# A change to a kernel

A Trainium2 kernel in Tile. Each change is traced through the code before it is run; then its result is given, and at the end why.

## The inputs

From the reference program:

~~~python
D_MODEL = 1024
BATCH = 1
SEQ = 256
DEPTH = 2
HEAD_DIM = 64
RET_HEADS = 4
FOX_HEADS = 4
RWKV_HEADS = 4
RET_W = RET_HEADS * HEAD_DIM
FOX_W = FOX_HEADS * HEAD_DIM
RWKV_W = RWKV_HEADS * HEAD_DIM
RET_CHUNK = 128
FOX_BLOCK = 128
ROPE_BASE = 10000.0
DECAY_LORA = 64
AAA_LORA = 64
GATE_LORA = 128
N_BRANCH = 3
D_FF = -(-(8 * D_MODEL) // (3 * 256)) * 256
NORM_EPS = 1e-6
RET_GN_EPS = 1e-5
RWKV_GN_EPS = 64e-5
RET_COLS = 4 * RET_W
FOX_COLS = 3 * FOX_W + FOX_HEADS
RWKV_COLS = 3 * RWKV_W + DECAY_LORA + AAA_LORA + GATE_LORA
GATE_COLS = N_BRANCH * D_MODEL
IN_COLS = RET_COLS + FOX_COLS + RWKV_COLS + GATE_COLS
kernel_name = "hybrid_retention_fox_rwkv7_gated_block"
_drawn_inputs = setup_inputs
def setup_inputs(seed: int = 0) -> dict:
    key = jax.random.key(seed)
    ks = jax.random.split(key, 32)
    f32 = jnp.float32
    nrm = lambda k, shape, s: (jax.random.normal(k, shape, f32) * s)
    L, D = DEPTH, D_MODEL
    return {
        "x": nrm(ks[0], (BATCH, SEQ, D), 1.0),
        "mix_norm": 1.0 + nrm(ks[1], (L, D), 0.02),
        "w_in": nrm(ks[2], (L, D, IN_COLS), D ** -0.5),
        "ret_gn": 1.0 + nrm(ks[3], (L, RET_W), 0.02),
        "fox_q_norm": 1.0 + nrm(ks[4], (L, HEAD_DIM), 0.02),
        "fox_k_norm": 1.0 + nrm(ks[5], (L, HEAD_DIM), 0.02),
        "fox_f_bias": 2.0 + nrm(ks[6], (L, FOX_HEADS), 0.5),
        "rwkv_mu": jax.random.uniform(ks[7], (L, RWKV_COLS), f32),
        "rwkv_w0": nrm(ks[8], (L, RWKV_W), 0.5),
        "rwkv_w2": nrm(ks[9], (L, DECAY_LORA, RWKV_W), 0.1),
        "rwkv_a0": nrm(ks[10], (L, RWKV_W), 0.1),
        "rwkv_a2": nrm(ks[11], (L, AAA_LORA, RWKV_W), 0.1),
        "rwkv_g2": nrm(ks[12], (L, GATE_LORA, RWKV_W), GATE_LORA ** -0.5),
        "rwkv_k_k": 0.85 + nrm(ks[13], (L, RWKV_W), 0.02),
        "rwkv_k_a": 1.0 + nrm(ks[14], (L, RWKV_W), 0.02),
        "rwkv_r_k": nrm(ks[15], (L, RWKV_W), 0.1),
        "rwkv_gn": 1.0 + nrm(ks[16], (L, RWKV_W), 0.02),
        "p_ret": nrm(ks[17], (L, RET_W, D), RET_W ** -0.5),
        "p_fox": nrm(ks[18], (L, FOX_W, D), FOX_W ** -0.5),
        "p_rwkv": nrm(ks[19], (L, RWKV_W, D), RWKV_W ** -0.5),
        "w_out": nrm(ks[20], (L, D, D), D ** -0.5),
        "ffn_norm": 1.0 + nrm(ks[21], (L, D), 0.02),
        "w_gate_up": nrm(ks[22], (L, D, 2 * D_FF), D ** -0.5),
        "w_down": nrm(ks[23], (L, D_FF, D), D_FF ** -0.5),
    }
def setup_inputs(seed=0):
    import zlib
    import numpy as np
    out = dict(_drawn_inputs(seed))
    spreads = {}
    factors = {'ret_gn': 6.434,
     'fox_q_norm': 8.0,
     'fox_k_norm': 8.0,
     'rwkv_k_k': 64.0,
     'rwkv_k_a': 5.611,
     'rwkv_gn': 6.255,
     'ffn_norm': 4.565}
    for name, (base, spread) in spreads.items():
        noise = np.random.default_rng([zlib.crc32(name.encode()), seed]).standard_normal(out[name].shape)
        drawn = base * np.exp(spread * noise) if base else spread * noise
        out[name] = __import__('jax').numpy.asarray(drawn.astype(out[name].dtype))
    for name, factor in factors.items():
        out[name] = (out[name] * factor).astype(out[name].dtype)
    return out
~~~

## The kernel

This version passes the check below. Parts that the changes do not touch are left out, as marked.

~~~python
from contextlib import ExitStack
import numpy as np
import concourse.bass as bass
import concourse.tile as tile
from concourse import mybir
F32 = mybir.dt.float32
F32R = mybir.dt.float32r
AF = mybir.ActivationFunctionType
ALU = mybir.AluOpType
AX = mybir.AxisListType
P = 128
T = 256
DM = 1024
KT = DM // P
DEPTH = 2
HD = 64
DFF = 2816
FT = DFF // P
C = 64
NC = T // C
B = 32
# ... lines 22 to 27 stand in the diff
    d = {}
    d["ident"] = np.eye(P, dtype=f)
    d["bones"] = (p[:, None] // HD == p[None, :] // HD).astype(f)
    d["sel"] = (p[:, None] // HD == np.arange(2)[None, :]).astype(f)
    t = np.arange(T)
    d["tri"] = np.stack([(p[:, None] + P * s) <= t[None, :] for s in range(2)], 1).astype(f)
    half = HD // 2
    inv = (10000.0 ** (-np.arange(half, dtype=f) / half)).astype(f)
    ang = (t.astype(f)[None, :] * inv[p % half][:, None]).astype(f)
    d["cos"] = np.cos(ang).astype(f)
    d["sin"] = (np.sin(ang) * np.where(p % HD < half, -1.0, 1.0)[:, None]).astype(f)
    lg = np.log1p(-np.exp2(-5.0 - np.arange(4, dtype=np.float64)))
    dist = t[None, None, :] - p[:, None, None]
    m = np.where(dist >= 0, np.exp(lg[None, :, None] * np.maximum(dist, 0)), 0.0) * HD ** -0.5
    d["retmask"] = m.astype(f)
# ... lines 43 to 45 left out
    d["smask"] = np.broadcast_to((np.arange(2 * T) % C != 0).astype(f), (P, 2 * T))
    s = p % C
    tt = np.arange(C)
    d["gmask"] = np.concatenate([s[:, None] <= tt[None, :], s[:, None] < tt[None, :]], 1).astype(f)
    d["nmask"] = ((s[:, None] // Q % 2 == 0) & (tt[None, :] // Q == s[:, None] // Q + 1)).astype(f)
    cols = [1e-6, 1e-6 * 0.5, 1e-5 * 0.5, 64e-5 * 0.5, 1.0, 10 * np.log(2.0), 0.0]
    d["cc"] = np.broadcast_to(np.array(cols, f)[None, :], (P, len(cols)))
# ... lines 53 to 75 left out
def pack_inputs(inp, depth=DEPTH):
# ... lines 77 to 83 left out
    for l in range(depth):
        fb = np.broadcast_to(f["fox_f_bias"][l][None, :], (P, 4))
# ... lines 86 to 127 left out
class Kernel:
    def __init__(self, ctx, tc, d, depth=DEPTH, debug=None):
# ... lines 130 to 134 left out
        self.raw = e(tc.tile_pool(name="raw", bufs=2))
        self.spl = e(tc.tile_pool(name="spl", bufs=4))
        self.xp = e(tc.tile_pool(name="xp", bufs=4))
        self.ps = e(tc.tile_pool(name="ps", bufs=4, space=bass.MemoryType.PSUM))
# ... lines 139 to 142 left out
        pz = self.ps.tile([P, T], F32, tag="fr", bufs=1, name="pz")
# ... lines 144 to 149 left out
        w0 = self.raw.tile([P, 2080], F32, tag="raw", name=self.nm("raw"))
# ... lines 151 to 178 left out
    def nm(self, s):
        self.uid += 1
        return f"{s}_{self.uid}"
    def blocks(self, src, n, width=P, per=8):
        raw = self.raw.tile([P, 2080], F32, tag="raw", name=self.nm("raw"))
# ... lines 184 to 188 left out
    def piece(self, raw, s, m, width=P):
        nc = self.nc
        r = raw[:, s * width:(s + m) * width]
        hi = self.spl.tile([P, 1040], F32R, tag="whi", name=self.nm("whi"))
# ... lines 193 to 202 left out
    def gemm_pair(self, src, xs, w=None, tag="mm"):
        ps = self.ps.tile([P, 2, T], F32, tag=tag, bufs=4 if tag == "mm" else 2, name=self.nm("mm"))
# ... lines 205 to 213 left out
    def rsqrt(self, pool, tag, ss, scale, eps_half, shape, bufs=None):
# ... lines 215 to 218 left out
        nc.vector.tensor_scalar(out=z, in0=ss, scalar1=0.5 * scale, scalar2=eps_half, op0=ALU.mult, op1=ALU.add)
# ... lines 220 to 223 left out
        nc.vector.scalar_tensor_tensor(out=y, in0=u, scalar=1.5, in1=y, op0=ALU.add, op1=ALU.mult)
# ... lines 225 to 237 left out
    def norm(self, l, gname, raw=None):
# ... lines 239 to 254 left out
    def rstd(self, acc, natural):
        nc = self.nc
        for j in range(4):
# ... lines 258 to 260 left out
            else:
                sq = self.xp.tile([P, 2, T], F32, tag="sq", bufs=1, name=self.nm("sq"))
                nc.scalar.activation(sq, x, AF.Square)
                nc.vector.tensor_tensor(out=acc, in0=acc, in1=sq, op=ALU.add)
        tot = self.xp.tile([P, T], F32, tag="tot", bufs=1, name=self.nm("tot"))
        nc.vector.tensor_tensor(out=tot, in0=acc[:, 0, :], in1=acc[:, 1, :], op=ALU.add)
        pss = self.ps.tile([P, T], F32, tag="fr", bufs=1, name=self.nm("pss"))
# ... lines 268 to 284 left out
    def gemm_v(self, src, width, xs):
        ps = [self.ps.tile([P, width], F32, tag="mm", name=self.nm("mv")) for _ in range(2)]
        w = self.blocks(src, KT, width=width, per=4)
        for k in range(KT):
            for t in range(2):
                self.mm3n(ps[t], xs[k], w[k], slice(t * P, (t + 1) * P), k == 0, k == KT - 1)
        return ps
    def b2(self, ap):
        return ap.unsqueeze(1).broadcast_to([P, 2, T])
    def layer(self, l):
        tc, nc, d = self.tc, self.nc, self.d
        xs, acc, w = self.norm(l, "mixg", None if l else self.w0)
        with ExitStack() as st:
            e = st.enter_context
            self.big = e(tc.tile_pool(name="big", bufs=1))
            self.t2 = e(tc.tile_pool(name="t2", bufs=13))
            self.sm = e(tc.tile_pool(name="sm", bufs=1))
# ... lines 302 to 308 stand in the diff
                        nc.tensor.transpose(ps[:, i, t * P:(t + 1) * P], self.merged[0, j // 2, t][:, o:o + P], self.c["ident"])
                hi, lo = self.split(self.t2, ps, [P, 2, T], ("t2", "t2"), scale=0.5)
                mx += [(hi[:, i, :], lo[:, i, :]) for i in range(2)]
            for j in range(4):
                ps = self.gemm_pair(d["wo"][l, j], mx)
                x = self.xp.tile([P, 2, T], F32, tag="x", bufs=5, name=self.nm("x"))
                nc.vector.tensor_tensor(out=x, in0=self.xt[j], in1=ps, op=ALU.add)
                self.xt[j] = x
        self.ffn(l)
    def mixers(self, l, xs, acc, w):
        self.y = [None] * 3
        self.merged = []
        self.need = None
        ps = self.gemm_pair(self.d["win"][l, 0], xs, w, tag="rw")
        rstd, rn = self.rstd(acc, True)
        rw = self.rwkv_in(l, xs, rstd, ps)
        clock = {"gemm": 0.0, "rwkv": 0.0}
        run = {"gemm": self.gemms(l, xs, rstd, rn), "rwkv": self.rwkv(l, rw)}
        self.start = []
        def step(n):
            try:
                clock[n] += next(run[n])
            except StopIteration:
                del run[n], clock[n]
            for m, g in self.start:
                run[m], clock[m] = g, clock["gemm"]
            self.start = []
        while run:
            n = min(clock, key=clock.get)
            if n == "gemm" and self.need is not None and self.need in run:
                n = self.need
            step(n)
    def gemms(self, l, xs, rstd, rn):
        nc, d = self.nc, self.d
# ... lines 343 to 355 stand in the diff
        for b in (0, 1, 2):
            for c in range(2):
                ps = [self.ps.tile([P, 512], F32, tag="mm", name=self.nm("mg")) for _ in range(2)]
                for k0 in (0, 4):
                    w = self.blocks(d["wgate"][l, b, c, :, k0 * 512:(k0 + 4) * 512], 4, width=512, per=2)
# ... lines 361 to 367 stand in the diff
                    gates[b, c, t] = g
            if b == 0:
# ... lines 370 to 376 stand in the diff
                for c in range(2):
                    for t in range(2):
                        ps = self.ps.tile([P, 512], F32, tag="mm", name=self.nm("pp"))
                        for k in range(2):
                            self.mm3n(ps, (y[0][:, k, :], y[1][:, k, :]), w[2 * c + k], slice(t * P, (t + 1) * P), k == 0, k == 1)
                        g = gates[bb, c, t]
# ... lines 383 to 390 stand in the diff
        xs, acc, _ = self.norm(l, "ffng")
        hs = []
        with ExitStack() as st:
            e = st.enter_context
            hp = e(tc.tile_pool(name="hp", bufs=1))
            ft = e(tc.tile_pool(name="ft", bufs=3))
            for j in range(FT // 2):
                pg = self.gemm_pair(d["wg"][l, j, 0], xs)
                if j == 0:
                    rstd, _ = self.rstd(acc, False)
                pu = self.gemm_pair(d["wg"][l, j, 1], xs)
                t = ft.tile([P, 2, T], F32, tag="t", name=self.nm("t"))
                nc.vector.tensor_tensor(out=t, in0=pg, in1=self.b2(rstd), op=ALU.mult)
                nc.scalar.activation(t, t, AF.Silu)
# ... lines 405 to 408 left out
            for j in range(4):
# ... lines 410 to 413 left out
                nc.gpsimd.tensor_tensor(out=x, in0=self.xt[j], in1=t, op=ALU.add)
                self.xt[j] = x
    def t512(self, name, dt=F32):
        return self.t2.tile([P, 2, T], dt, tag="t2", name=self.nm(name))
    def rwkv_in(self, l, xs, rstd, ps):
        nc = self.nc
        rav = self.big.tile([P, 2 * NC, 3 * C], F32, tag="q6", bufs=1, name=self.nm("rav"))
# ... lines 421 to 425 left out
        def mix(j, pj, dd):
            for i in range(2):
                nc.vector.scalar_tensor_tensor(out=dst[j][:, i, :], in0=dd[:, i, :], scalar=self.prm(l, "mu", 2 * j + i),
                                               in1=pj[:, i, 1:], op0=ALU.mult, op1=ALU.add)
        last = None
        for j in range(4):
            if j:
                ps = self.gemm_pair(self.d["win"][l, j], xs, tag="rw" if j == 1 else "mm")
            pj = self.big.tile([P, 2, T + 1], F32, tag="pj", bufs=2, name=self.nm("pj"))
# ... lines 435 to 444 left out
    def ch(ap):
        return ap.rearrange("p a (c t) -> p (a c) t", t=C)
    def rwkv(self, l, rw):
        nc, c = self.nc, self.c
        r, k, v, wg, rav = rw
        big, sm = self.big, self.sm
        pt = lambda n: self.ps.tile([P, 2, T], F32, tag="rw", bufs=2, name=self.nm(n))
        ch = self.ch
        fl = lambda t: t.rearrange("p a t -> p (a t)")
        xw = sm.tile([P, T], F32, name="xw")
        nc.scalar.activation(xw[:64, :], wg[0:64, 0, :], AF.Tanh)
        sg = sm.tile([P, T], F32, name="sg")
        nc.scalar.activation(sg, wg[:, 1, :], AF.Tanh, scale=0.5)
        nc.vector.tensor_scalar(out=sg, in0=sg, scalar1=0.5, scalar2=0.5, op0=ALU.mult, op1=ALU.add)
# ... lines 459 to 464 stand in the diff
            nc.tensor.matmul(pa[:, i, :], w2a2[64:128, i * P:(i + 1) * P], wg[64:128, 0, :], start=True, stop=True)
        hb = sm.tile([P, 12], F32, name="hb")
        nc.gpsimd.tensor_scalar(out=hb[:, 0:4], in0=self.prm(l, "w0", 0, 4), scalar1=0.5, scalar2=None, op0=ALU.mult)
        nc.gpsimd.tensor_scalar(out=hb[:, 4:6], in0=self.prm(l, "ka", 0, 2), scalar1=0.5, scalar2=None, op0=ALU.mult)
        nc.gpsimd.tensor_scalar(out=hb[:, 6:8], in0=self.prm(l, "ka", 0, 2), scalar1=-0.5, scalar2=1.0, op0=ALU.mult, op1=ALU.add)
        tw, ta = self.t512("tw"), self.t512("ta")
        for i in range(2):
            nc.scalar.activation(tw[:, i, :], pw[:, i, :], AF.Tanh, scale=0.5, bias=hb[:, i:i + 1])
            nc.scalar.activation(ta[:, i, :], pa[:, i, :], AF.Tanh, scale=0.5, bias=hb[:, 2 + i:3 + i])
        pg = pt("pg")
        for i in range(2):
# ... lines 476 to 482 stand in the diff
        nc.sync.dma_start(smask, self.dc("smask"))
        nc.vector.tensor_tensor_scan(out=fl(sc), data0=fl(smask), data1=fl(tw), initial=0.0, op0=ALU.mult, op1=ALU.add)
        pp = big.tile([P, 2 * NC, C + 1], F32, name="pdec")
        nc.gpsimd.memset(pp[:, :, 0:1], 1.0)
# ... lines 487 to 497 stand in the diff
        nc.vector.tensor_scalar(out=m, in0=pss, scalar1=1e-24, scalar2=None, op0=ALU.max)
        nc.scalar.activation(y, m, AF.Ln, scale=float(2.0 ** 20))
        nc.scalar.activation(y, y, AF.Exp, scale=-0.5, bias=self.cc(5))
        nc.scalar.activation(u, y, AF.Square)
# ... lines 502 to 508 stand in the diff
        nc.vector.scalar_tensor_tensor(out=ka, in0=ta, scalar=1.0, in1=kkr, op0=ALU.add, op1=ALU.mult)
        nc.vector.scalar_tensor_tensor(out=bk[:, :, 0:C], in0=ch(ka), scalar=0.5, in1=ch(pinv), op0=ALU.mult, op1=ALU.mult)
        k2 = self.t512("k2")
        for i in range(2):
            nc.scalar.activation(k2[:, i, :], ta[:, i, :], AF.Identity, scale=hb[:, 4 + i:5 + i], bias=hb[:, 6 + i:7 + i])
        nc.vector.tensor_tensor(out=k2, in0=k2, in1=k, op=ALU.mult)
        nc.vector.tensor_tensor(out=bk[:, :, C:2 * C], in0=ch(k2), in1=ch(pinv), op=ALU.mult)
        nc.vector.tensor_tensor(out=rav[:, :, 0:C], in0=ch(r), in1=pp[:, :, 1:], op=ALU.mult)
        nc.gpsimd.tensor_copy(rav[:, :, 2 * C:], ch(v))
        rs = self.t2.tile([P, 2, NC, C], F32, tag="t2", name=self.nm("rs"))
        r4 = rav.rearrange("p (a c) x -> p a c x", a=2)
# ... lines 520 to 534 stand in the diff
        gg = big.tile([P, NU, 3 * C], F32, name="gg")
        for a in range(2):
            pg2 = [self.ps.tile([P, NC, 2 * C], F32, tag="rw", bufs=2, name=self.nm("pgm")) for _ in range(2)]
            for q in range(NC):
                for h in range(2):
                    nc.tensor.matmul(pg2[h][:, q, :], bk[hs[h], a * NC + q, :], rav[hs[h], a * NC + q, 0:2 * C],
                                     start=True, stop=True)
# ... lines 542 to 548 stand in the diff
            o = b * Q
            nc.sync.dma_start(d1[b].rearrange("u s t -> s u t"), gg[o:o + Q, :, 2 * C + o:2 * C + o + Q])
        lt = big.tile([P, Q, Q], F32, name="lt")
        for g4 in range(2):
            nc.sync.dma_start(lt[g4 * 64:(g4 + 1) * 64].rearrange("p s t -> p (s t)"), d1.rearrange("b u s t -> (b u) (s t)"))
        nc.gpsimd.memset(lt.rearrange("p s t -> p (s t)")[:, 0:Q * Q:Q + 1], 1.0)
        ti = big.tile([P, 8, Q], F32, name="ti")
        nc.sync.dma_start(ti, self.dc("tinit"))
        tt = big.tile([P, NU, C], F32, tag="q4", bufs=6, name=self.nm("tt"))
        nc.gpsimd.memset(tt[0:C], 0.0)
        nn = big.tile([P, NU, C], F32, name="nn")
        nc.gpsimd.tensor_tensor(out=nn[0:C], in0=gg[0:C, :, 2 * C:], in1=c["nmask"][0:C].unsqueeze(1).broadcast_to([C, NU, C]), op=ALU.mult)
        idn = c["ident"]
        ma = big.tile([P, NU, 2 * C], F32, tag="q8", bufs=2, name=self.nm("ma"))
        uw = big.tile([P, NU, 2 * C], F32, tag="q8", bufs=2, name=self.nm("uw"))
        for which in range(2):
            for a in range(2):
                us = slice(a * 2 * NC, (a + 1) * 2 * NC)
                ptr = self.ps.tile([P, 2 * NC, 64], F32, tag="rw", bufs=2, name=self.nm("ptr"))
                for q in range(NC):
                    src = bk[:, a * NC + q, :] if which else rav[:, a * NC + q, C:]
                    nc.tensor.transpose(ptr[:, 2 * q:2 * q + 2, :].rearrange("p h d -> p (h d)"), src, idn)
                if which:
                    nc.scalar.copy(gg[:, us, 0:C], ptr)
                else:
                    nc.scalar.copy(ma[0:64, us, C:], ptr[0:64])
                    mean = sm.tile([P, 2 * NC], F32, tag="mean", bufs=2, name=self.nm("mean"))
# ... lines 576 to 589 stand in the diff
            nc.vector.tensor_tensor(out=tmp[:, :, 0:n], in0=ti[:, :, 0:n],
# ... lines 591 to 604 stand in the diff
            nc.vector.transpose(dn[0:C], tt[0:C, us])
            px = self.ps.tile([P, 8, C], F32, tag="rw", bufs=2, name=self.nm("pn1"))
            for u in range(8):
                nc.tensor.matmul(px[0:C, u, :], nn[0:C, u0 + u, :], dn[0:C, u, :], start=True, stop=True)
            vn = self.t2.tile([P, 8, C], F32, tag="t2", name=self.nm("vn"))
            nc.scalar.copy(vn[0:C], px[0:C])
            px = self.ps.tile([P, 8, C], F32, tag="rw", bufs=2, name=self.nm("pn2"))
# ... lines 612 to 618 stand in the diff
        px = self.ps.tile([P, NU, B], F32, tag="rw", bufs=2, name=self.nm("px1"))
        for u in range(NU):
            nc.tensor.matmul(px[B:C, u, :], gg[0:B, u, 2 * C + B:], t1[0:B, u, :], start=True, stop=True, tile_position=(0, B))
        nc.scalar.copy(v1[B:C], px[B:C])
        px = self.ps.tile([P, NU, B], F32, tag="rw", bufs=2, name=self.nm("px2"))
# ... lines 624 to 636 stand in the diff
            for q in range(1, NC):
                for h in range(2):
                    u = unit(a, q, h)
                    nc.tensor.matmul(pa[hs[h], q - 1, :], uw[0:64, u, C:], gg[0:64, u, 0:2 * C], start=True, stop=True,
                                     tile_position=(0, h * 64))
# ... lines 642 to 648 stand in the diff
                pS = self.ps.tile([P, 64], F32, tag="rw", bufs=2, name=self.nm("pS"))
                for h in range(2):
                    u = unit(a, q, h)
                    nc.tensor.matmul(pS[hs[h], :], gg[:, u, 0:C], uw[:, u, 0:C], start=True, stop=q == 0,
                                     tile_position=(0, h * 64))
                    if q:
                        nc.tensor.matmul(pS[hs[h], :], ar[hs[h], a, q, 0:C], S[a][q - 1][hs[h], :], start=False, stop=True)
                ns = sm.tile([P, 64], F32, tag="S", bufs=2 * NC - 2, name=self.nm("S"))
                if q == 0:
                    nc.vector.tensor_copy(ns, pS)
                else:
# ... lines 660 to 666 stand in the diff
                for h in range(2):
                    u = unit(a, q, h)
                    nc.tensor.matmul(py[hs[h], a, q, :], uw[:, u, 0:C], gg[:, u, C:2 * C], start=True, stop=q == 0,
# ... lines 670 to 679 stand in the diff
        yn = self.t512("yn")
        for a in range(2):
            nc.vector.scalar_tensor_tensor(out=yn[:, a, :], in0=py[:, a].rearrange("p c t -> p (c t)"),
                                           scalar=self.prm(l, "rgn", a), in1=rsd[:, a, :], op0=ALU.mult, op1=ALU.mult)
        nc.vector.tensor_tensor(out=yn, in0=yn, in1=bon, op=ALU.add)
        nc.vector.tensor_tensor(out=yn, in0=yn, in1=g, op=ALU.mult)
        self.dbg("rwkv", l, yn)
        self.y[2] = self.split(self.t2, yn, [P, 2, T], ("t2", "t2"))
    def fox_in(self, l, xs, rstd, rn, got):
        nc = self.nc
        q, k = self.t512("fq"), self.t512("fk")
        for j, t in ((4, q), (5, k)):
            ps = self.win(l, j, xs)
            nc.vector.tensor_tensor(out=t, in0=ps, in1=self.b2(rstd), op=ALU.mult)
            yield
        pv = self.gemm_v(self.d["wv"][l, :, 0:KT * 260], 260, xs)
        v = self.t512("fv")
        z = self.sm.tile([P, 2, 4], F32, name="fz")
        for t in range(2):
            nc.scalar.activation(v[:, t, :], pv[t][:, 0:256], AF.Copy, scale=rn[:, t:t + 1])
            nc.vector.scalar_tensor_tensor(out=z[:, t, :], in0=pv[t][:, 256:260], scalar=rn[:, t:t + 1],
                                           in1=self.prm(l, "fb", 0, 4), op0=ALU.mult, op1=ALU.add)
        got += [q, k, v, z]
        yield
    def fox(self, l, fx):
        nc, c = self.nc, self.c
        q, k, v, z = fx
        big, sm = self.big, self.sm
        fl = lambda t: t.rearrange("p a t -> p (a t)")
        pt = lambda n, shape: self.ps.tile(shape, F32, tag="fr", bufs=1, name=self.nm(n))
        na, lf = sm.tile([P, 2, 4], F32, name="na"), sm.tile([P, 2, 4], F32, name="lf")
        nc.vector.scalar_tensor_tensor(out=na, in0=z, scalar=-1.0, in1=z, op0=ALU.mult, op1=ALU.min)
# ... lines 712 to 717 stand in the diff
        crow = sm.tile([4, T], F32, name="crow")
        nc.scalar.copy(crow, pc[0:4, :])
        dc = self.dr.tile([4, T], F32, name=f"dc_{l}")
        nc.sync.dma_start(dc, crow)
        ck = big.tile([P, 4, T], F32, tag="q4", bufs=6, name=self.nm("ck"))
        nc.sync.dma_start(ck.rearrange("p h t -> p (h t)"), dc.rearrange("h t -> (h t)").partition_broadcast(P))
        pq = pt("pcq", [P, 2, 4])
        nc.tensor.matmul(pq[:, 0, :], c["tri"][:, 0, 0:P], lf[:, 0, :], start=True, stop=True)
        nc.tensor.matmul(pq[:, 1, :], c["tri"][:, 0, P:T], lf[:, 0, :], start=True, stop=False)
# ... lines 727 to 735 stand in the diff
        gqk = sm.tile([P, 1], F32, name="gqk")
        nc.vector.tensor_tensor(out=gqk, in0=self.prm(l, "fq"), in1=self.prm(l, "fk"), op=ALU.mult)
        nc.vector.scalar_tensor_tensor(out=k, in0=k, scalar=gqk, in1=rk, op0=ALU.mult, op1=ALU.mult)
        sq2 = self.t512("fsq2")
        nc.scalar.activation(sq2, q, AF.Square)
        pn = pt("pn", [P, 2, 2, 2])
        for t in range(2):
            for a in range(2):
# ... lines 744 to 750 stand in the diff
            n = P * (t + 1)
            lg = big.tile([P, 4, T], F32, tag="q4", bufs=6, name=self.nm("lg"))
            for h in range(4):
                a, s = h // 2, slice((h % 2) * 64, (h % 2) * 64 + 64)
                pl = self.ps.tile([P, T], F32, tag="fr", bufs=1, name=self.nm("pl"))
                nc.tensor.matmul(pl[:, 0:n], q[s, a, t * P:(t + 1) * P], k[s, a, 0:n], start=True, stop=True)
                bias = self.sm.tile([P, T], F32, tag="fbias", bufs=2, name=self.nm("fbias"))
                nc.vector.scalar_tensor_tensor(out=bias[:, 0:n], in0=ck[:, h, 0:n], scalar=cq[:, t, h:h + 1],
                                               in1=c["foxmask"][:, T - n:T], op0=ALU.subtract, op1=ALU.add)
                nc.vector.scalar_tensor_tensor(out=lg[:, h, 0:n], in0=pl[:, 0:n], scalar=rq[:, t, a, h % 2:h % 2 + 1],
                                               in1=bias[:, 0:n], op0=ALU.mult, op1=ALU.subtract)
            nmx = sm.tile([P, 4], F32, tag="nmx", bufs=2, name=self.nm("nmx"))
            nc.vector.tensor_reduce(out=nmx, in_=lg[:, :, 0:n], axis=AX.X, op=ALU.max, negate=True)
            sums = sm.tile([P, 4], F32, tag="sums", bufs=2, name=self.nm("sums"))
            for h in range(4):
                nc.scalar.activation(lg[:, h, 0:n], lg[:, h, 0:n], AF.Exp, bias=nmx[:, h:h + 1], accum_out=sums[:, h:h + 1])
            rc = sm.tile([P, 4], F32, tag="rc", bufs=2, name=self.nm("rc"))
            nc.vector.reciprocal(rc, sums)
            for h in range(4):
                nc.vector.tensor_scalar(out=lg[:, h, 0:n], in0=lg[:, h, 0:n], scalar1=rc[:, h:h + 1], scalar2=None, op0=ALU.mult)
            for b in range(t + 1):
                px = self.ps.tile([P, 4, P], F32, tag="fr", bufs=1, name=self.nm("px"))
                for h in range(4):
                    nc.tensor.transpose(px[:, h, :], lg[:, h, b * P:(b + 1) * P], c["ident"])
                if b == 0:
# ... lines 776 to 782 stand in the diff
            vs = slice(h * 64, h * 64 + 64)
            nc.tensor.matmul(py[s, a, 0:P], v[:, 0, vs], pT0[:, h, 0:P], start=True, stop=True)
            nc.tensor.matmul(py[s, a, P:T], v[:, 0, vs], pT0[:, h, P:T], start=True, stop=False)
            nc.tensor.matmul(py[s, a, P:T], v[:, 1, vs], pT1[:, h, :], start=False, stop=True)
        self.dbg("fox", l, py)
        self.y[1] = self.split(self.t2, py, [P, 2, T], ("t2", "t2"))
    def ret_in(self, l, xs, rstd, rn, got):
        nc = self.nc
        qk = self.big.tile([P, 4, T], F32, tag="q4", bufs=6, name=self.nm("rqk"))
        for j in (6, 7):
            ps = self.win(l, j, xs)
            nc.vector.tensor_tensor(out=qk[:, 2 * (j - 6):2 * (j - 6) + 2, :], in0=ps, in1=self.b2(rstd), op=ALU.mult)
            yield
        g = self.t512("rg")
        ps = self.win(l, 8, xs)
        nc.vector.tensor_tensor(out=g, in0=ps, in1=self.b2(rstd), op=ALU.mult)
        yield
        pv = self.gemm_v(self.d["wv"][l, :, KT * 260:], 256, xs)
        v = self.t2.tile([P, 2, 4, 64], F32, tag="t2", name=self.nm("rv"))
        for t in range(2):
            nc.scalar.activation(v[:, t].rearrange("p h d -> p (h d)"), pv[t], AF.Copy, scale=rn[:, t:t + 1])
        got += [qk, g, v]
        yield
    def ret(self, l, rt):
        nc, c = self.nc, self.c
        qk, g, v = rt
        big, sm = self.big, self.sm
        fl = lambda t: t.rearrange("p a t -> p (a t)")
        b4 = lambda ap: ap.unsqueeze(1).broadcast_to([P, 4, T])
        sw = big.tile([P, 4, T], F32, tag="q4", bufs=6, name=self.nm("rsw"))
        for i in range(4):
            o = (i ^ 1) * 32
            nc.sync.dma_start(sw[i * 32:i * 32 + 32], qk[o:o + 32])
        cs = self.t512("cs")
        nc.sync.dma_start(cs[:, 0, :], self.dc("cos"))
        nc.sync.dma_start(cs[:, 1, :], self.dc("sin"))
# ... lines 819 to 825 stand in the diff
            nc.vector.scalar_tensor_tensor(out=v[:, t], in0=vm[:, t].unsqueeze(2).broadcast_to([P, 4, 64]),
                                           scalar=-1.0 / HD, in1=v[:, t], op0=ALU.mult, op1=ALU.add)
        sg = self.t512("rsg")
        nc.scalar.activation(sg, g, AF.Tanh, scale=0.5)
        nc.vector.scalar_tensor_tensor(out=g, in0=sg, scalar=1.0, in1=g, op0=ALU.add, op1=ALU.mult)
        gh = sm.tile([P, 2], F32, name="rgh")
        nc.gpsimd.tensor_scalar(out=gh, in0=self.prm(l, "retgn", 0, 2), scalar1=0.5, scalar2=None, op0=ALU.mult)
        sc = big.tile([P, 4, T], F32, tag="q4", bufs=6, name=self.nm("rsc"))
        sc1 = self.t2.tile([P, 4, P], F32, tag="t2", name=self.nm("rsc1"))
        rmask = big.tile([P, 4, T], F32, tag="q4", bufs=6, name=self.nm("rmask"))
        nc.sync.dma_start(rmask, self.dc("retmask"))
        for h in range(4):
            a, s = h // 2, slice((h % 2) * 64, (h % 2) * 64 + 64)
            ps = self.ps.tile([P, 384], F32, tag="fr", bufs=1, name=self.nm("psc"))
            nc.tensor.matmul(ps[:, 0:T], qk[s, 2 + a, 0:P], qk[s, a, :], start=True, stop=True)
# ... lines 841 to 857 stand in the diff
        for a in range(2):
            nc.vector.scalar_tensor_tensor(out=y[:, a, :], in0=y[:, a, :], scalar=gh[:, a:a + 1], in1=rs[:, a, :], op0=ALU.mult, op1=ALU.mult)
        nc.vector.tensor_tensor(out=y, in0=y, in1=g, op=ALU.mult)
        self.dbg("ret", l, y)
        self.y[0] = self.split(self.t2, y, [P, 2, T], ("t2", "t2"))
    def dbg(self, name, l, t):
        ap = self.debug.get((name, l))
        if ap is not None:
            o = self.t512("dbg")
            self.nc.vector.tensor_copy(o, t)
            self.nc.sync.dma_start(ap, o)
    def finish(self):
        for j in range(4):
            self.nc.sync.dma_start(self.d["out"][:, 2 * j:2 * j + 2, :], self.xt[j])
def build(tc, d, depth=DEPTH, debug=None):
# ... lines 873 to 892 left out
~~~

## The check

Each version is built for the chip and then run in the instruction-level simulator with its race detector on. The run must end, and the outputs must be finite and agree with the reference within bounds. A version can fail by a data race, a semaphore race, a deadlock, NaN or inf, wrong values, a read of memory that it has not written, or a refusal by the build. The simulator fills memory that was never written with NaN and refuses most reads of bytes that still belong to an earlier tile. Tile gives a tile its slot at its first write; tiles of one tag take their slots in the order in which the code first writes them, while other ready work may be reordered; a deadlock over slots is found when the kernel is built.

## Change 1, to the kernel above

~~~diff
--- before.py
+++ after.py
@@ -22,6 +22,7 @@
 Q = 16
 NEG = 1e30
 HALF_EXP = -0.5 * float(np.exp(-0.5))
+PACE = {'gemms0': 6.0, 'gemms1': 6.0, 'gemms2': 0.0, 'gemms3': 6.0, 'gemms4': 0.0, 'gemms5': 6.5, 'rwkv0': 4.0, 'rwkv1': 4.0, 'rwkv2': 4.0, 'rwkv3': 2.0, 'rwkv4': 8.0, 'rwkv5': 6.0, 'rwkv6': 1.0, 'rwkv7': 3.0, 'rwkv8': 6.0, 'rwkv9': 3.0, 'rwkv10': 3.0, 'rwkv11': 2.0, 'rwkv12': 6.0, 'rwkv13': 4.0, 'rwkv14': 4.0, 'rwkv15': 4.0, 'rwkv16': 3.0, 'rwkv17': 1.5, 'rwkv18': 2.0, 'rwkv19': 1.0, 'fox0': 4.0, 'fox1': 4.0, 'fox2': 1.0, 'fox3': 8.0, 'fox4': 10.0, 'ret0': 6.0, 'ret1': 3.0, 'ret2': 4.0, 'ret3': 1.0}
 def _consts():
     p = np.arange(P)
     f = np.float32
@@ -302,7 +303,7 @@
             self.mixers(l, xs, acc, w)
             mx = []
             for j in range(4):
-                ps = self.ps.tile([P, 2, T], F32, tag="mm", name=self.nm("pt"))
+                ps = self.ps.tile([P, 2, T], F32, tag="rw", bufs=2, name=self.nm("pt"))
                 for i in range(2):
                     o = (2 * j + i) % 4 * P
                     for t in range(2):
@@ -343,13 +344,13 @@
         fx = []
         self.need = None
         for _ in self.fox_in(l, xs, rstd, rn, fx):
-            yield 6.0
+            yield PACE["gemms0"]
         self.start.append(("fox", self.fox(l, fx)))
         rt = []
         for _ in self.ret_in(l, xs, rstd, rn, rt):
-            yield 6.0
+            yield PACE["gemms1"]
         self.start.append(("ret", self.ret(l, rt)))
-        yield 0.0
+        yield PACE["gemms2"]
         sc = self.sm.tile([P, 2], F32, name="gsc")
         nc.vector.tensor_scalar(out=sc, in0=rn, scalar1=0.5, scalar2=None, op0=ALU.mult)
         gates = {}
@@ -361,7 +362,7 @@
                     for k in range(4):
                         for t in range(2):
                             self.mm3n(ps[t], xs[k0 + k], w[k], slice(t * P, (t + 1) * P), k0 + k == 0, k0 + k == KT - 1)
-                    yield 6.0
+                    yield PACE["gemms3"]
                 for t in range(2):
                     g = self.big.tile([P, 512], F32, tag="gate", bufs=8, name=self.nm("gate"))
                     nc.scalar.activation(g, ps[t], AF.Tanh, scale=sc[:, t:t + 1])
@@ -370,7 +371,7 @@
                 continue
             for bb in ((0, 1) if b == 1 else (2,)):
                 self.need = ("ret", "fox", "rwkv")[bb]
-                yield 0.0
+                yield PACE["gemms4"]
                 self.need = None
                 y = self.y[bb]
                 w = self.blocks(d["pp"][l, bb], 4, width=512, per=2)
@@ -383,8 +384,8 @@
                         nc.vector.scalar_tensor_tensor(out=g, in0=g, scalar=1.0, in1=ps, op0=ALU.add, op1=ALU.mult)
                         if bb:
                             m = gates[0, c, t]
-                            nc.gpsimd.tensor_tensor(out=m, in0=m, in1=g, op=ALU.add)
-                yield 6.5
+                            (nc.vector if bb == 2 else nc.gpsimd).tensor_tensor(out=m, in0=m, in1=g, op=ALU.add)
+                yield PACE["gemms5"]
         self.merged = gates
     def ffn(self, l):
         tc, nc, d = self.tc, self.nc, self.d
@@ -459,6 +460,7 @@
         lora = self.t512("lora")
         nc.sync.dma_start(fl(lora), self.d["par"][l, :, P_RES:])
         w2a2, g2 = lora[:, 0, :], lora[:, 1, :]
+        yield PACE["rwkv0"]
         pw, pa = pt("pw"), pt("pa")
         for i in range(2):
             nc.tensor.matmul(pw[:, i, :], w2a2[0:64, i * P:(i + 1) * P], xw[0:64, :], start=True, stop=True)
@@ -476,7 +478,7 @@
             nc.tensor.matmul(pg[:, i, :], g2[:, i * P:(i + 1) * P], sg, start=True, stop=True)
         g = self.t512("g")
         nc.scalar.copy(g, pg)
-        yield 4.0
+        yield PACE["rwkv1"]
         nc.vector.tensor_scalar(out=tw, in0=tw, scalar1=1.0, scalar2=None, op0=ALU.add)
         sc = self.t512("sc")
         smask = self.t512("smask")
@@ -487,11 +489,12 @@
         nc.scalar.activation(pp[:, :, 1:], ch(sc), AF.Exp, scale=HALF_EXP)
         pinv = self.t512("pinv")
         nc.scalar.activation(pinv, sc, AF.Exp, scale=-HALF_EXP)
-        yield 4.0
+        yield PACE["rwkv2"]
         kkr, sq = self.t512("kkr"), self.t512("kksq")
         for i in range(2):
             nc.scalar.activation(kkr[:, i, :], k[:, i, :], AF.Identity, scale=self.prm(l, "kk", i))
         nc.scalar.activation(sq, kkr, AF.Square)
+        yield PACE["rwkv3"]
         pss = pt("pss")
         nc.tensor.matmul(fl(pss), c["bones"], fl(sq), start=True, stop=True)
         m, y, u = self.t512("m"), self.t512("y"), self.t512("u")
@@ -502,7 +505,7 @@
         nc.vector.scalar_tensor_tensor(out=u, in0=u, scalar=-0.5, in1=m, op0=ALU.mult, op1=ALU.mult)
         nc.vector.scalar_tensor_tensor(out=y, in0=u, scalar=1.5, in1=y, op0=ALU.add, op1=ALU.mult)
         nc.vector.tensor_tensor(out=kkr, in0=kkr, in1=y, op=ALU.mult)
-        yield 8.0
+        yield PACE["rwkv4"]
         bk = big.tile([P, 2 * NC, 2 * C], F32, tag="q4", bufs=6, name=self.nm("bk"))
         nc.vector.scalar_tensor_tensor(out=rav[:, :, C:2 * C], in0=ch(kkr), scalar=-1.0, in1=pp[:, :, 0:C], op0=ALU.mult, op1=ALU.mult)
         ka = self.t512("ka")
@@ -520,15 +523,16 @@
         p4 = pp.rearrange("p (a c) x -> p a c x", a=2)
         pend = p4[:, :, 0:NC - 1, C:C + 1].broadcast_to([P, 2, NC - 1, C])
         nc.gpsimd.tensor_tensor(out=rs[:, :, 1:, :], in0=r4[:, :, 1:, 0:C], in1=pend, op=ALU.mult)
-        yield 6.0
+        yield PACE["rwkv5"]
         rkk = self.t512("rkk")
         for i in range(2):
             nc.vector.scalar_tensor_tensor(out=rkk[:, i, :], in0=r[:, i, :], scalar=self.prm(l, "rk", i), in1=k2[:, i, :], op0=ALU.mult, op1=ALU.mult)
+        yield PACE["rwkv6"]
         pb = pt("pb")
         nc.tensor.matmul(fl(pb), c["bones"], fl(rkk), start=True, stop=True)
         bon = self.t512("bon")
         nc.vector.tensor_tensor(out=bon, in0=v, in1=pb, op=ALU.mult)
-        yield 3.0
+        yield PACE["rwkv7"]
         NU = 4 * NC
         unit = lambda a, q, h: (a * NC + q) * 2 + h
         hs = (slice(0, 64), slice(64, P))
@@ -542,7 +546,7 @@
             for h in range(2):
                 nc.vector.tensor_tensor(out=gg[:, unit(a, 0, h):unit(a + 1, 0, 0):2, C:], in0=pg2[h],
                                         in1=c["gmask"].unsqueeze(1).broadcast_to([P, NC, 2 * C]), op=ALU.mult)
-        yield 6.0
+        yield PACE["rwkv8"]
         d1 = self.dr.tile([4, NU, Q, Q], F32, name=f"d1_{l}")
         d2 = self.dr.tile([4, NU, Q, Q], F32, name=f"d2_{l}")
         for b in range(4):
@@ -576,14 +580,14 @@
                     nc.vector.tensor_reduce(out=mean[64:P], in_=ptr[64:P], axis=AX.X, op=ALU.add)
                     nc.vector.scalar_tensor_tensor(out=uw[64:P, us, 0:C], in0=mean[64:P].unsqueeze(2).broadcast_to([64, 2 * NC, 64]),
                                                    scalar=-1.0 / HD, in1=ptr[64:P], op0=ALU.mult, op1=ALU.add)
-            yield 3.0
+            yield PACE["rwkv9"]
         for u0 in range(0, NU, 8):
             pm = self.ps.tile([P, 8, 64], F32, tag="rw", bufs=2, name=self.nm("pm"))
             for u in range(8):
                 nc.tensor.matmul(pm[0:64, u, :], gg[64:P, u0 + u, 2 * C:], uw[64:P, u0 + u, 0:C], start=True, stop=True,
                                  tile_position=(64, 0))
             nc.scalar.copy(ma[0:64, u0:u0 + 8, 0:C], pm[0:64])
-        yield 3.0
+        yield PACE["rwkv10"]
         tmp = big.tile([P, 8, Q], F32, name="ttmp")
         for i in range(1, Q):
             n = i + 1
@@ -591,14 +595,14 @@
                                     in1=lt[:, 0:n, i].unsqueeze(1).broadcast_to([P, 8, n]), op=ALU.mult)
             nc.vector.tensor_reduce(out=ti[:, :, i], in_=tmp[:, :, 0:n], axis=AX.X, op=ALU.add)
             if i % 6 == 0:
-                yield 2.0
+                yield PACE["rwkv11"]
         for g4 in range(2):
             nc.sync.dma_start(d2.rearrange("b u c j -> (b u) c j")[:, g4 * 8:(g4 + 1) * 8, :].rearrange("q c j -> q (c j)"),
                               ti[g4 * 64:(g4 + 1) * 64].rearrange("p c j -> p (c j)"))
         for b in range(4):
             o = b * Q
             nc.sync.dma_start(tt[o:o + Q, :, o:o + Q], d2[b].rearrange("u c j -> c u j"))
-        yield 6.0
+        yield PACE["rwkv12"]
         for u0 in range(0, NU, 8):
             us = slice(u0, u0 + 8)
             dn = self.t2.tile([P, 8, C], F32, tag="t2", name=self.nm("dn"))
@@ -612,7 +616,7 @@
             for u in range(8):
                 nc.tensor.matmul(px[0:C, u, :], vn[0:C, u, :], tt[0:C, u0 + u, :], start=True, stop=True)
             nc.vector.tensor_tensor(out=tt[0:C, us], in0=tt[0:C, us], in1=px[0:C], op=ALU.add)
-        yield 4.0
+        yield PACE["rwkv13"]
         t1 = self.t2.tile([P, NU, B], F32, tag="t2", name=self.nm("t1"))
         nc.vector.transpose(t1[0:B], tt[0:B, :, 0:B])
         v1 = self.t2.tile([P, NU, B], F32, tag="t2", name=self.nm("v1"))
@@ -624,13 +628,13 @@
         for u in range(NU):
             nc.tensor.matmul(px[0:B, u, :], v1[B:C, u, :], tt[B:C, u, B:], start=True, stop=True, tile_position=(B, 0))
         nc.scalar.copy(tt[0:B, :, B:], px[0:B])
-        yield 4.0
+        yield PACE["rwkv14"]
         for u0 in range(0, NU, 4):
             pu = self.ps.tile([P, 4, 2 * C], F32, tag="rw", bufs=2, name=self.nm("pu"))
             for u in range(4):
                 nc.tensor.matmul(pu[0:64, u, :], tt[0:64, u0 + u, :], ma[0:64, u0 + u, :], start=True, stop=True)
             nc.scalar.copy(uw[0:64, u0:u0 + 4, :], pu[0:64])
-        yield 4.0
+        yield PACE["rwkv15"]
         ar = big.tile([P, 2, NC, 2 * C], F32, tag="q4", bufs=6, name=self.nm("ar"))
         for a in range(2):
             pa = self.ps.tile([P, NC - 1, 2 * C], F32, tag="rw", bufs=2, name=self.nm("par"))
@@ -642,7 +646,7 @@
             nc.vector.tensor_tensor(out=ar[:, a, 1:, :], in0=pa, op=ALU.mult,
                                     in1=p4[:, a, 0:NC - 1, C:C + 1].broadcast_to([P, NC - 1, 2 * C]))
         nc.vector.tensor_tensor(out=ar[:, :, 1:, C:], in0=ar[:, :, 1:, C:], in1=rs[:, :, 1:, :], op=ALU.add)
-        yield 3.0
+        yield PACE["rwkv16"]
         S = [[None] * NC for _ in range(2)]
         for q in range(NC - 1):
             for a in range(2):
@@ -660,7 +664,7 @@
                     nc.vector.scalar_tensor_tensor(out=ns, in0=S[a][q - 1], scalar=pp[:, a * NC + q - 1, C:C + 1], in1=pS,
                                                    op0=ALU.mult, op1=ALU.add)
                 S[a][q] = ns
-            yield 1.5
+            yield PACE["rwkv17"]
         py = self.ps.tile([P, 2, NC, C], F32, tag="ry", bufs=1, name=self.nm("py"))
         for q in range(NC):
             for a in range(2):
@@ -670,10 +674,11 @@
                                      tile_position=(0, h * 64))
                     if q:
                         nc.tensor.matmul(py[hs[h], a, q, :], S[a][q - 1][hs[h], :], ar[hs[h], a, q, C:], start=False, stop=True)
-        yield 2.0
+        yield PACE["rwkv18"]
         pyf = py.rearrange("p a c t -> p (a c t)")
         ysq = self.t512("ysq")
         nc.scalar.activation(fl(ysq), pyf, AF.Square)
+        yield PACE["rwkv19"]
         pv = pt("pv")
         nc.tensor.matmul(fl(pv), c["bones"], fl(ysq), start=True, stop=True)
         rsd = self.rsqrt(self.t2, "t2", pv, 1.0 / HD, 0.5 * 64e-5, [P, 2, T])
@@ -712,6 +717,7 @@
         nc.scalar.activation(na, na, AF.Exp)
         nc.scalar.activation(na, na, AF.Ln, bias=self.cc(4))
         nc.vector.scalar_tensor_tensor(out=lf, in0=z, scalar=0.0, in1=na, op0=ALU.min, op1=ALU.subtract)
+        yield PACE["fox0"]
         pc = pt("pc", [P, T])
         for t in range(2):
             nc.tensor.matmul(pc[0:4, :], lf[:, t, :], c["tri"][:, t, :], start=t == 0, stop=t == 1)
@@ -727,9 +733,10 @@
         nc.tensor.matmul(pq[:, 1, :], c["tri"][:, 1, P:T], lf[:, 1, :], start=False, stop=True)
         cq = sm.tile([P, 2, 4], F32, name="cq")
         nc.vector.tensor_copy(cq, pq)
-        yield 4.0
+        yield PACE["fox1"]
         sq = self.t512("fsq")
         nc.scalar.activation(sq, k, AF.Square)
+        yield PACE["fox2"]
         pk = pt("pk", [P, 2, T])
         nc.tensor.matmul(fl(pk), c["bones"], fl(sq), start=True, stop=True)
         rk = self.rsqrt(self.t2, "t2", pk, 1.0 / HD, 0.5e-6, [P, 2, T])
@@ -744,7 +751,7 @@
                 nc.tensor.matmul(pn[:, t, a, :], sq2[:, a, t * P:(t + 1) * P], c["sel"], start=True, stop=True)
         rq = self.rsqrt(sm, "rq", pn, 1.0 / HD, 0.5e-6, [P, 2, 2, 2], 3)
         nc.vector.tensor_scalar(out=rq, in0=rq, scalar1=HD ** -0.5, scalar2=None, op0=ALU.mult)
-        yield 8.0
+        yield PACE["fox3"]
         pT0 = big.tile([P, 4, T], F32, tag="q4", bufs=6, name=self.nm("pT0"))
         pT1 = self.t2.tile([P, 4, P], F32, tag="t2", name=self.nm("pT1"))
         for t in range(2):
@@ -776,7 +783,7 @@
                     nc.scalar.copy(pT0[:, :, t * P:(t + 1) * P], px)
                 else:
                     nc.scalar.copy(pT1, px)
-            yield 10.0
+            yield PACE["fox4"]
         py = self.ps.tile([P, 2, T], F32, tag="fr", bufs=1, name=self.nm("pyf"))
         for h in range(4):
             a, s = h // 2, slice((h % 2) * 64, (h % 2) * 64 + 64)
@@ -819,7 +826,7 @@
         nc.gpsimd.tensor_tensor(out=qk, in0=qk, in1=b4(cs[:, 0, :]), op=ALU.mult)
         nc.vector.tensor_tensor(out=sw, in0=sw, in1=b4(cs[:, 1, :]), op=ALU.mult)
         nc.vector.tensor_tensor(out=qk, in0=qk, in1=sw, op=ALU.add)
-        yield 6.0
+        yield PACE["ret0"]
         vm = sm.tile([P, 2, 4], F32, name="vm")
         nc.vector.tensor_reduce(out=vm, in_=v, axis=AX.X, op=ALU.add)
         for t in range(2):
@@ -841,17 +848,18 @@
             nc.tensor.matmul(ps[:, T:], qk[s, 2 + a, P:T], qk[s, a, P:T], start=True, stop=True)
             nc.vector.tensor_tensor(out=sc[:, h, :], in0=ps[:, 0:T], in1=rmask[:, h, :], op=ALU.mult)
             nc.vector.tensor_tensor(out=sc1[:, h, :], in0=ps[:, T:], in1=rmask[:, h, 0:P], op=ALU.mult)
-            yield 3.0
+            yield PACE["ret1"]
         py = self.ps.tile([P, 2, T], F32, tag="fr", bufs=1, name=self.nm("pyr"))
         for h in range(4):
             a, s = h // 2, slice((h % 2) * 64, (h % 2) * 64 + 64)
             nc.tensor.matmul(py[s, a, 0:P], v[:, 0, h, :], sc[:, h, 0:P], start=True, stop=True)
             nc.tensor.matmul(py[s, a, P:T], v[:, 0, h, :], sc[:, h, P:T], start=True, stop=False)
             nc.tensor.matmul(py[s, a, P:T], v[:, 1, h, :], sc1[:, h, :], start=False, stop=True)
-        yield 4.0
+        yield PACE["ret2"]
         y, sq = self.t512("ry"), self.t512("rsq")
         nc.scalar.activation(sq, py, AF.Square)
         nc.scalar.copy(y, py)
+        yield PACE["ret3"]
         pv = self.ps.tile([P, 2, T], F32, tag="fr", bufs=1, name=self.nm("pvr"))
         nc.tensor.matmul(fl(pv), c["bones"], fl(sq), start=True, stop=True)
         rs = self.rsqrt(self.t2, "t2", pv, 1.0 / HD, 0.5e-5, [P, 2, T])
~~~

### Trace

1. Hunks in order.
- `PACE`: a dict of floats; each existing `yield` reads its old number from it.
- `layer`: the transpose tile `pt` moves from tag "mm" to "rw", bufs=2.
- `gemms`: yields renamed; the merge add for `bb == 2` moves from gpsimd to vector.
- `rwkv`: new yields `rwkv0` (4.0), `rwkv3` (2.0), `rwkv6` (1.0), `rwkv19` (1.0).
- `fox`: new yields `fox0` (4.0), `fox2` (1.0).
- `ret`: new yield `ret3` (1.0).
New yields move no instruction within a generator, but they change the interleaving that `mixers` traces, hence the first-write order in the shared tags "t2" (13), "q4" (6) and "fr" (1).

2. Names. Used keys are gemms0-5, rwkv0-19, fox0-4, ret0-3; all are in the dict. Closed by the dict line.

3. `pt` in "rw". The loop runs after `self.mixers` returns, when every "rw" tile of `rwkv` has its last reader traced. Each `pt` is [P, 2, 256] F32, 2 KiB, one bank, read by `self.split`. Tag "rw" already has two slots of that size, so no bank is added.

4. Merge add on vector. `m` and `g` are both SBUF F32 [P, 512] tiles of tag "gate", starting at partition 0. Two SBUF inputs in the same quadrant are legal on VectorE. The earlier gpsimd write of `m` (bb == 1) is ordered by Tile's dependency tracking. This closes.

5. PSUM across new yields. At `rwkv0`, `pw` and `pa` do not yet exist; at `rwkv3`, `rwkv6`, `fox0` and `fox2` the next PSUM tile comes after the yield. At `ret3` both readers of `py` are already traced. At `rwkv19`, `py` is in tag "ry", not in "rw" or "fr". No new yield holds an "fr" tile.

6. Does the new interleaving still fit the slots? `n = min(clock, key=clock.get)` picks the smallest clock, with ties going to the earlier key: gemm, rwkv, fox, ret.
The old order first: rwkv 0→4→8, gemm 6→12, rwkv 8→16, gemm 12→18, rwkv 16→22, gemm 18→24 (fox starts at 24), rwkv 22→25, gemm 24→30, fox 24→28, rwkv 25→31, fox 28→36, gemm 30→36, rwkv 31→34→37, gemm 36→42, fox 36→46 (t=0), rwkv 37→40→42, gemm 42→42 (ret starts at 42) and →48, rwkv 42→44, ret 42→48, rwkv 44→50, fox 46→56 (t=1). Then ret at 48 traces `sc` and `rmask`. So fox's second `lg` comes before `rsc` and `rmask`.

7. The new order, start: gemm 0→6, rwkv 0→4 (`rwkv0`), 4→8, gemm 6→12, rwkv 8→12, gemm 12→18 (`fv`), rwkv 12→14 (`rwkv3`), 14→22. "t2" peaks in that last step. If `r`, `k`, `v`, `wg` are "t2" tiles (the lines are left out), then `r`, `k`, `v`, `fq`, `fk`, `fv`, `ta`, `g`, `pinv`, `kkr` with `m`, `y`, `u` make 13, `kksq` being freed by the `pss` matmul. That fits on this count.

8. Continuing: gemm 18→24, fox starts at 24; rwkv 22→28 (`bk`); gemm 24→30; fox 24→28 (`fox0`); rwkv 28→29 (`rwkv6`); fox 28→32 (`ck`); rwkv 29→32; gemm 30→36; rwkv 32→38 (`gg`); fox 32→33 (`fox2`), 33→41; gemm 36→42 (`rv`); rwkv 38→41 (`tt` memset, which=0), 41→44 (which=1, last reads of `bk`); fox 41→51 (t=0: `lg`, then `pT0`); gemm 42→42 (ret starts at 42), then →48; ret 42→48 (`rsw`, done); rwkv 44→47→49; gemm 48→54; ret 48→51; rwkv 49→51, 51→57; fox at 51 (t=1).
So ret's step at 48 now comes before fox's t=1: fox was delayed by 5 units in total, while ret's start stayed at 42.

9. "q4" when fox's t=1 first writes `lg`. Holders:
- `rqk`: `qk[s, 2 + a, ...]` is still to be read for h=1..3.
- `ck`: read by the t=1 `bias` lines.
- `tt`: still to be read by `dn`, `t1` and `pu`.
- `pT0`: written in t=0, its second half and the `py` reads to come.
- `rsc`: written for h=0 before `yield PACE["ret1"]`.
- `rmask`: read for h=1..3.
That is six of `bufs=6`. `rsw`, `bk` and the first `lg` are finished. The second `lg` is the seventh and must await a release.

10. Can any of the six leave without `lg`? `rqk`, `rmask` and `rsc` need the h=1..3 `psc` tiles, tag "fr", `bufs=1`. Those are traced after fox's `pl` for t=1, h=0, which takes the one "fr" slot first; `pl` is released only after the instruction `out=lg[:, h, 0:n], in0=pl[:, 0:n]`. So they wait on `lg`. `pT0` waits on `px`, the transpose of `lg`. `ck` is read up to h=3, but `fbias` has bufs=2 and each bias tile is released by an `lg` write, so h=2 cannot start.

11. That leaves `tt`, which belongs to rwkv and touches neither "fr" nor `lg` directly. Its next reader is `nc.vector.transpose(dn[0:C], tt[0:C, us])`, traced in the rwkv step at 57. `dn` is a "t2" tile. Fox's step at 51 also writes a "t2" tile: `nc.scalar.copy(pT1, px)` in the b=1 trip, traced before `dn`. Tiles of one tag are first written in code order, so `dn` may not be written before `pT1`. `pT1` needs `px`, which needs `lg`; `lg` needs a "q4" slot; `tt` frees one only after `dn`. The cycle closes even though "t2" has free slots.

12. Could the scheduler escape by reordering other ready work? The cycle uses only first-write order within the tags "q4", "fr" and "t2", plus true data dependencies. Was this cycle open in the old order? There, `lg` for t=1 preceded `rsc` and `rmask`, with `rqk`, `ck`, `tt`, `pT0` and a finished `rsw` ahead of it, so a slot was available. The old order escapes; the new one does not.

13. Weighing. Operands, engines and PSUM moves close. The slot cycle of steps 9 to 11 depends only on trace order fixed by the paces, so it holds on every schedule, in the first layer already, and would be met while the kernel is built. The forecast is a deadlock over slots: fox's second `lg` waits for a "q4" slot while `tt` waits behind `pT1`. The remaining doubt is an allocation in the left-out lines.

Verdict before the run: it deadlocks (chance of passing: 10 in 100).

### Result

The version deadlocked.

~~~text
DeadlockException: Deadlock detected!
Tile fbias_202_1301 (needed by I-1302, InstTensorScalarPtr from kernel.py::765) is waiting for a slot of tag 'fbias' of pool 'sm' (bufs=2); all of that tag's slots are held by fbias_198_1291, fbias_200_1296.
Tile pl_199_1294 (needed by I-1295, InstMatmult from kernel.py::763) is waiting for a slot of tag 'fr' of pool 'ps' (bufs=1); all of that tag's slots are held by pl_197_1289.
Tile lg_196_1288 (needed by I-1293, InstTensorScalarPtr from kernel.py::767) is waiting for a slot of tag 'q4' of pool 'big' (bufs=6); all of that tag's slots are held by ck_118_846, pT0_160_1088, rmask_194_1257, rqk_99_695, rsc_192_1255, tt_151_1052.
Tile whi_330_1935 (needed by I-1937, InstTensorCopy from kernel.py::195) is waiting for a slot of tag 'whi' of pool 'spl' (bufs=4); all of that tag's slots are held by whi_310_1845, whi_312_1849, whi_319_1887, whi_321_1891.
Tile raw_343_2007 (needed by I-2008, InstDMACopy from kernel.py::185) is waiting for a slot of tag 'raw' of pool 'raw' (bufs=2); all of that tag's slots are held by raw_329_1933, raw_334_1967.
If the tiles on a line above must be live at the same time, raise bufs= for their tag or give some of them another tag.
  line 896, in kernel: with tile.TileContext(nc) as tc:
~~~

## Trying a fix

Steps 8 to 11 found it: `lg_196` waits on "q4" (bufs=6), held by exactly step 9's six; `pl_199` and `fbias_202` show step 10's blocks. `PACE` can put ret's step after fox's at 51: `ret0` 10.0 moves only ret, 48 to 52.

~~~diff
--- before.py
+++ after.py
@@ -23,5 +23,5 @@
 NEG = 1e30
 HALF_EXP = -0.5 * float(np.exp(-0.5))
-PACE = {'gemms0': 6.0, 'gemms1': 6.0, 'gemms2': 0.0, 'gemms3': 6.0, 'gemms4': 0.0, 'gemms5': 6.5, 'rwkv0': 4.0, 'rwkv1': 4.0, 'rwkv2': 4.0, 'rwkv3': 2.0, 'rwkv4': 8.0, 'rwkv5': 6.0, 'rwkv6': 1.0, 'rwkv7': 3.0, 'rwkv8': 6.0, 'rwkv9': 3.0, 'rwkv10': 3.0, 'rwkv11': 2.0, 'rwkv12': 6.0, 'rwkv13': 4.0, 'rwkv14': 4.0, 'rwkv15': 4.0, 'rwkv16': 3.0, 'rwkv17': 1.5, 'rwkv18': 2.0, 'rwkv19': 1.0, 'fox0': 4.0, 'fox1': 4.0, 'fox2': 1.0, 'fox3': 8.0, 'fox4': 10.0, 'ret0': 6.0, 'ret1': 3.0, 'ret2': 4.0, 'ret3': 1.0}
+PACE = {'gemms0': 6.0, 'gemms1': 6.0, 'gemms2': 0.0, 'gemms3': 6.0, 'gemms4': 0.0, 'gemms5': 6.5, 'rwkv0': 4.0, 'rwkv1': 4.0, 'rwkv2': 4.0, 'rwkv3': 2.0, 'rwkv4': 8.0, 'rwkv5': 6.0, 'rwkv6': 1.0, 'rwkv7': 3.0, 'rwkv8': 6.0, 'rwkv9': 3.0, 'rwkv10': 3.0, 'rwkv11': 2.0, 'rwkv12': 6.0, 'rwkv13': 4.0, 'rwkv14': 4.0, 'rwkv15': 4.0, 'rwkv16': 3.0, 'rwkv17': 1.5, 'rwkv18': 2.0, 'rwkv19': 1.0, 'fox0': 4.0, 'fox1': 4.0, 'fox2': 1.0, 'fox3': 8.0, 'fox4': 10.0, 'ret0': 10.0, 'ret1': 3.0, 'ret2': 4.0, 'ret3': 1.0}
 def _consts():
     p = np.arange(P)
~~~

Ret now runs 42→52, so fox's t=1 at 51 writes `lg` before `rmask` and `rsc`; `rqk`, `ck`, `tt`, `pT0` and a finished `rsw` leave it a "q4" slot. Fox ends at 61, before ret's `pyr` at 64 is held across `ret2`. "t2" then likely carries about ten to twelve of 13 tiles. The risk is a later slot cycle through left-out temporaries; it weighs little, since rwkv and gemm keep their paces. Chance of passing: 85 in 100.

The patched version passed the check.

The run confirms that `ret0` at 10.0 ends the slot deadlock for these paces, and that no second fault shows in the check; nothing was run on a chip. It prints no live-tile count, so the forecast's ten to twelve "t2" tiles, which rest on left-out lines, stay unconfirmed. The patch cures the fault and gives up only ret's earlier place. The six "q4" slots stay tight: repricing another pace needs a recount.

## Why change 1 failed

The deciding rule comes from the check's text: tiles of one tag are first written in the order in which the code writes them. Here `mixers` sets that order from the clocks. Before the change, fox's second trip stood at 46, ahead of ret's step at 48, so the second `lg` took its slot before `rsc` and `rmask`. That order protected these lines; the patch restores it with 51 against 52.

On a chip. The build stops while the instructions are being ordered, so no program exists and nothing reaches a chip.

The trace in hindsight. Step 12 misstates a detail: beside data dependencies it names only the tags "q4", "fr" and "t2", yet the hold on `ck` in step 10 also rests on the two slots of "fbias". Its conclusion stands. Steps 8 to 11 decided it, and the pass of the patched version, in which ret's step falls after fox's second trip, bears out the order they found.

Step 11's link from `tt` through `dn` to `pT1` agrees with the held `tt_151` and with the stated rule, but no message line names it.

Step 7 rested partly on left-out lines for `r`, `k` and `v`; the message reports no "t2" wait. Step 13's doubt about an unseen allocation is settled, since all six holders are printed tiles.

To carry over. When a change adds or reprices yields in interleaved generators that share tile tags, replay the clocks and recount the live tiles of each tag at every first write. Then follow each holder's remaining readers through the other tags' first-write order, here "fr", "fbias" and "t2".
